# A change to a kernel

A Trainium2 kernel in raw Bass. Each change is traced through the code before it is run; then its result is given, and at the end why.

## The inputs

From the reference program:

~~~python
D_MODEL = 2048
BATCH = 1
SEQ = 256
DEPTH = 2
N_MIXERS = 2
N_MOBA = (DEPTH + 1) // 2
N_RET = DEPTH // 2
MOBA_HEAD_DIM = 128
MOBA_HEADS = D_MODEL // MOBA_HEAD_DIM
MOBA_BLOCK = 256
MOBA_TOPK = 3
MOBA_Q_CHUNK = 32
ROPE_THETA = 10000.0
RET_HEADS = max(4, D_MODEL // 256)
RET_QK_DIM = D_MODEL // RET_HEADS
RET_V_DIM = 2 * D_MODEL // RET_HEADS
RET_CHUNK = 256
GN_EPS = 1e-5
FFN_DIM = 256 * ((8 * D_MODEL // 3 + 255) // 256)
CONV_WIDTH = 3
LN_EPS = 1e-5
DEEPNORM_ALPHA = (2 * DEPTH) ** 0.25
DEEPNORM_BETA = (8 * DEPTH) ** -0.25
PAD_MULT = math.lcm(MOBA_BLOCK, RET_CHUNK, MOBA_Q_CHUNK)
kernel_name = "moba_retnet_convffn_deepnorm_hybrid"
_drawn_inputs = setup_inputs
def setup_inputs(seed: int = 0) -> dict:
    key = jax.random.key(seed)
    ks = jax.random.split(key, 14)
    D, F = D_MODEL, FFN_DIM
    nrm = lambda k, shape, scale: jax.random.normal(k, shape, jnp.float32) * scale
    return {
        "x": nrm(ks[0], (BATCH, SEQ, D), 1.0),
        "moba_wqkv": nrm(ks[1], (N_MOBA, D, 3 * D), D ** -0.5),
        "moba_wo": nrm(ks[2], (N_MOBA, D, D), D ** -0.5 * DEEPNORM_BETA),
        "ret_wq": nrm(ks[3], (N_RET, D, RET_HEADS * RET_QK_DIM), D ** -0.5),
        "ret_wk": nrm(ks[4], (N_RET, D, RET_HEADS * RET_QK_DIM), D ** -0.5),
        "ret_wv": nrm(ks[5], (N_RET, D, RET_HEADS * RET_V_DIM), D ** -0.5),
        "ret_wg": nrm(ks[6], (N_RET, D, RET_HEADS * RET_V_DIM), D ** -0.5),
        "ret_wo": nrm(ks[7], (N_RET, RET_HEADS * RET_V_DIM, D),
                      (RET_HEADS * RET_V_DIM) ** -0.5 * DEEPNORM_BETA),
        "ffn_w_in": nrm(ks[8], (DEPTH, D, 2 * F), D ** -0.5),
        "ffn_conv_w": nrm(ks[9], (DEPTH, CONV_WIDTH, 2 * F), CONV_WIDTH ** -0.5),
        "ffn_conv_b": nrm(ks[10], (DEPTH, 2 * F), 0.01),
        "ffn_w_out": nrm(ks[11], (DEPTH, F, D), F ** -0.5 * DEEPNORM_BETA),
        "ln_g": 1.0 + nrm(ks[12], (DEPTH, 2, D), 0.02),
        "ln_b": nrm(ks[13], (DEPTH, 2, D), 0.02),
    }
def setup_inputs(seed=0):
    import zlib
    import numpy as np
    out = dict(_drawn_inputs(seed))
    spreads = {}
    factors = {'ffn_conv_b': 8.0}
    for name, (base, spread) in spreads.items():
        noise = np.random.default_rng([zlib.crc32(name.encode()), seed]).standard_normal(out[name].shape)
        drawn = base * np.exp(spread * noise) if base else spread * noise
        out[name] = __import__('jax').numpy.asarray(drawn.astype(out[name].dtype))
    for name, factor in factors.items():
        out[name] = (out[name] * factor).astype(out[name].dtype)
    return out
~~~

## The kernel

This version passes the check below. Parts that the changes do not touch are left out, as marked.

~~~python
from contextlib import ExitStack
import concourse.bass as bass
import numpy as np
from concourse import mybir
F32 = mybir.dt.float32
F32R = mybir.dt.float32r
ALU = mybir.AluOpType
ACT = mybir.ActivationFunctionType
AX_X = mybir.AxisListType.X
P = 128
D = 2048
SEQ = 256
DEPTH = 2
TT = SEQ // P
KT = D // P
COLS = 512
CK = 2
CHUNK = CK * COLS
RING = 4
HEADS = D // P
GROUP = COLS // P
GROUPS = HEADS // GROUP
RHEADS = 8
RDK = D // RHEADS
F = 256 * ((8 * D // 3 + 255) // 256)
FT = F // P
FSTEPS = F // COLS
NBLK = D // COLS
ALPHA = float((2 * DEPTH) ** 0.25)
EPS = 1e-5
NEG = -3.0e38
PIECE = CK * P
PIECES = D // PIECE
# ... lines 34 to 37 left out
X_LOADS = [slice(0, PIECE), slice(PIECE, COLS)] + [slice(c, c + COLS) for c in range(COLS, D, COLS)]
STORES = [(0, slice(c, c + COLS)) for c in range(0, D, COLS)] + [
    (1, slice(c, c + COLS)) for c in range(0, D - COLS, COLS)] + [
    (1, slice(c, c + PIECE)) for c in range(D - COLS, D, PIECE)]
TOKENS, FEATURES = (0, 0), (32, 48)
SLOT = CHUNK + 64
AHEAD = 4
FIRST_DONE = [None, 1, 2, 3, 4]
XCH = KT // CK
RCH = 2 * D // P // CK
HCH = FT // CK
XQ, RQ = XCH // RING, RCH // RING
OQ = 2 * HCH // RING
Q_ATTN = 0
Q_ATTN_LOOP = Q_ATTN + XQ
Q_WO = Q_ATTN_LOOP + GROUPS * 3 * XQ - XQ
Q_FFN0 = Q_WO + NBLK * XQ + 1
Q_OUT0 = Q_FFN0 + 2 * FSTEPS * XQ - 1
Q_RET = Q_OUT0 + NBLK // 2 * OQ + 1
Q_RET_LOOP = Q_RET + 1
Q_RWO = Q_RET_LOOP + RHEADS * 3 * XQ - XQ
Q_FFN1 = Q_RWO + NBLK * RQ + 1
Q_OUT1 = Q_FFN1 + 2 * FSTEPS * XQ - 1
TURNS = Q_OUT1 + NBLK // 2 * OQ
EARLY_FROM = [None, (Q_WO + 2 * XQ, XCH), (Q_OUT0 + OQ, HCH + 12), (Q_RWO + 3 * RQ, RCH - 2 * RING),
              (Q_OUT1 + OQ, HCH + 6)]
LAST_CHUNK = [None, 2 * XCH, 2 * HCH, RCH, 2 * HCH - RING]
N_WO = GROUPS
N_FFN0 = N_WO + NBLK // 2
N_OUT0 = N_FFN0 + FSTEPS
N_RET = N_OUT0 + NBLK // 2
N_RWO = N_RET + RHEADS
N_FFN1 = N_RWO + NBLK // 2
N_OUT1 = N_FFN1 + FSTEPS
NB_OUT0 = N_WO + NBLK // 2
NB_RET = NB_OUT0 + NBLK // 2
NB_RWO = NB_RET + RHEADS
NB_OUT1 = NB_RWO + NBLK // 2
NC_FFN0 = GROUPS
NC_RET = NC_FFN0 + FSTEPS
NC_FFN1 = NC_RET + RHEADS
NEXT_TURN = [None, Q_FFN0, Q_RET, Q_FFN1, TURNS]
B_USED = [None, NB_OUT0, NB_RET, NB_OUT1, NB_OUT1 + NBLK // 2]
PART_BEFORE = [None, 0, NORMS, 2 * NORMS, 3 * NORMS]
UNIT_COLS = [(t, slice(n * COLS, (n + 1) * COLS)) for t, n in UNITS]
def position(i, early):
    return i if early is None or i < early else i + min((i - early) // 2, RING)
def early_position(stage, s):
    turn, first = EARLY_FROM[stage]
    return RING * turn + first + 3 * s + 2
def build_trunk(nc, x, weights, attn_tab, causal, ident_in, ret_tab, decay_tab, conv_in, ln_g, ln_b, out):
    with ExitStack() as ctx:
        def sb(name, shape, dt=F32):
            return ctx.enter_context(nc.sbuf_tensor(name, shape, dt))
        def sem(name):
            return ctx.enter_context(nc.semaphore(name))
        h = sb("h", [P, TT, D])
        x_parts = sb("x_parts", [P, KT, 2, SEQ], F32R)
        x_hi, x_lo = x_parts[:, :, 0], x_parts[:, :, 1]
        x_parts_at = nc.sbuf_base - 4 * KT * 2 * SEQ
        raw = sb("raw", [P, RING, CK, COLS])
        w_hi = sb("w_hi", [P, RING, SLOT], F32R)
# ... lines 100 to 106 stand in the diff
        gn_stats = sb("gn_stats", [P, TT, 6])
        gn_mv = sb("gn_mv", [P, TT, 2])
        gn_ve = sb("gn_ve", [P, TT])
        gn_rstd = sb("gn_rstd", [P, TT])
        neg_half = sb("neg_half", [P, TT])
        eps_tile = sb("eps_tile", [P, TT])
        row_max = sb("row_max", [P, TT])
        neg_max = sb("neg_max", [P, 2, TT])
        row_sum = sb("row_sum", [P, 2, TT])
        row_inv = sb("row_inv", [P, 2, TT])
        word = 4
        idle_tile = sb("idle_tile", [P, 3 * P], F32R)
        sb("align", [P, 32])
        arena = sb("arena", [P, 2 * FT * SEQ])
        arena_at = nc.sbuf_base - word * 2 * FT * SEQ
        side = sb("side", [P, 2 * D])
        side_at = nc.sbuf_base - word * 2 * D
        def views(start, *parts):
            size = word * (2 * FT * SEQ if start == arena_at else 2 * D)
            got, at = [], 0
            for name, shape, dt in parts:
                got.append(nc.alloc_sbuf_tensor_at(name, shape, dt, offset=start + at))
# ... lines 129 to 131 left out
        ln_gain, ln_bias = views(side_at, ("ln_gain", [P, D], F32), ("ln_bias", [P, D], F32))
        conv_u, conv_g, conv_v = views(side_at, ("conv_u", [P, 4, SEQ], F32), ("conv_g", [P, 4, SEQ], F32),
                                       ("conv_v", [P, 4, SEQ], F32))
        gate_tok = nc.alloc_sbuf_tensor_at("gate_tok", [P, TT, COLS], F32, offset=side_at + 2 * word * 4 * SEQ)
        rot_a, rot_b, decay_sb = views(side_at, ("rot_a", [P, 4, SEQ], F32), ("rot_b", [P, 4, SEQ], F32),
                                       ("decay_sb", [P, RHEADS, SEQ], F32))
        o_hi, o_lo, q_t, k_t, v_sb, arot_a, arot_b, acos, asin, mask, probs, probs_t = views(
            arena_at, ("o_hi", [P, HEADS, SEQ], F32R), ("o_lo", [P, HEADS, SEQ], F32R),
            ("q_t", [P, GROUP, SEQ], F32), ("k_t", [P, GROUP, SEQ], F32), ("v_sb", [P, TT, COLS], F32),
# ... lines 141 to 143 left out
        hid_hi, hid_lo = views(arena_at, ("hid_hi", [P, FT, SEQ], F32R), ("hid_lo", [P, FT, SEQ], F32R))
        y_hi, y_lo, qk_r, rv_hi, rv_lo, gate, gy, s_t, rcos, rsin = views(
            arena_at, ("y_hi", [P, 2 * KT, SEQ], F32R), ("y_lo", [P, 2 * KT, SEQ], F32R),
            ("qk_r", [P, 2, 2, SEQ], F32), ("rv_hi", [P, TT, COLS], F32R), ("rv_lo", [P, TT, COLS], F32R), ("gate", [P, TT, COLS], F32),
            ("gy", [P, TT, COLS], F32), ("s_t", [P, 3 * P], F32), ("rcos", [P, SEQ], F32),
            ("rsin", [P, SEQ], F32))
        s_hi, s_lo = views(side_at, ("s_hi", [P, 3 * P], F32R), ("s_lo", [P, 3 * P], F32R))
        def early_views(stage, hi_at, lo_at, start=arena_at):
            return [nc.alloc_sbuf_tensor_at(f"early_{n}{stage}", [P, RING, CK, COLS], F32R, offset=start + at)
# ... lines 153 to 156 left out
        acc_ab, acc_cm = [ctx.enter_context(nc.psum_tensor(n, [P, 4, COLS], F32)) for n in ("acc_ab", "acc_cm")]
        acc_a, acc_b, acc_c, mid = acc_ab[:, 0:2], acc_ab[:, 2:4], acc_cm[:, 0:2], acc_cm[:, 2:4]
        def parts(s, place):
            return [w[:, s, at:at + CHUNK].rearrange("p (k n) -> p k n", k=CK)
                    for w, at in zip((w_hi, w_lo), place)]
        def by_feature(acc):
            return acc.rearrange("p b (f n) -> p (b f) n", n=SEQ)
        def x_bank(p):
            return by_feature((mid, acc_c)[p // 2 % 2])[:, 2 * (p % 2):2 * (p % 2) + 2]
        def unit_bank(u):
            return (mid, acc_c)[u // 2 % 2][:, u % 2].rearrange("p (f n) -> p f n", n=P)
# ... lines 168 to 173 left out
        x_in = [sem(f"x_in{q}") for q in range(len(X_LOADS))]
        raw_in = [sem(f"raw_in{s}") for s in range(RING)]
        tables_in = sem("tables_in")
        conv_par_in = sem("conv_par_in")
        ident_in_sem = sem("ident_in_sem")
        ret_tables_in = sem("ret_tables_in")
        ln_params_in = sem("ln_params_in")
        out_stored = sem("out_stored")
        hi_ready = sem("hi_ready")
        lo_ready = sem("lo_ready")
        products = sem("products")
        first_tile = sem("first_tile")
        a_free, b_free, c_free = sem("a_free"), sem("b_free"), sem("c_free")
        x_turned, x_hi_done, x_ready = sem("x_turned"), sem("x_hi_done"), sem("x_ready")
        arot_part, arot_done = sem("arot_part"), sem("arot_done")
        scores, masked, maxed, neg_maxed = sem("scores"), sem("masked"), sem("maxed"), sem("neg_maxed")
        exps, inverted, normed = sem("exps"), sem("inverted"), sem("normed")
        p_turned, p_copied, o_done, o_hi_done, o_ready = (
            sem("p_turned"), sem("p_copied"), sem("o_done"), sem("o_hi_done"), sem("o_ready"))
        gate_turned = sem("gate_turned")
        conv_copied, conv_start, conv_tap, gelu_done, gated, hid_hi_done, hid_ready = (
            sem("conv_copied"), sem("conv_start"), sem("conv_tap"), sem("gelu_done"), sem("gated"), sem("hid_hi_done"),
            sem("hid_ready"))
        summed, ln_stat, ln_mean, ln_eps, ln_scale, ln_part, ln_done = (
            sem("summed"), sem("ln_stat"), sem("ln_mean"), sem("ln_eps"), sem("ln_scale"),
            sem("ln_part"), sem("ln_done"))
        rrot_part, rrot_done, rscores, decayed, y_done, gn_stat, gn_mean, gn_eps, gn_scale, gn_done = (
            sem("rrot_part"), sem("rrot_done"), sem("rscores"), sem("decayed"), sem("y_done"),
            sem("gn_stat"), sem("gn_mean"), sem("gn_eps"), sem("gn_scale"), sem("gn_done"))
        y_gated, y_turned, y_hi_done, y_ready = (
            sem("y_gated"), sem("y_turned"), sem("y_hi_done"), sem("y_ready"))
        half0_in, half0_hi, half0_ready = sem("half0_in"), sem("half0_hi"), sem("half0_ready")
# ... lines 206 to 211 stand in the diff
            engine.wait_ge(ln_done, NORMS * 3 + i + 1)
            engine.dma_start(out[t * P:(t + 1) * P, cols], h[:, t, cols]).then_inc(out_stored, 16)
        @block.sync
        def _(sp):
            def load(s, chunk):
                sp.dma_start(raw[:, s], weights[chunk]).then_inc(raw_in[s], 16)
            def load_x(q):
                c = X_LOADS[q]
                sp.dma_start(h[:, :, c], x[:, c].rearrange("(t p) n -> p t n", p=P)).then_inc(x_in[q], 16)
            def load_half(k, signal):
                sp.dma_start(raw[:, 0, k], weights[0, :, k]).then_inc(signal, 16)
            load_half(0, half0_in)
            load_x(0)
            load_half(1, raw_in[0])
            load_x(1)
            load(1, 1)
            load_x(2)
            load(2, 2)
            load_x(3)
            load(3, 3)
            load_x(4)
            with sp.Fori(0, TURNS - 1) as i:
                for s in range(RING):
                    sp.wait_ge(lo_ready, RING * i + (s + 1))
                    sp.dma_start(raw[:, s], weights[bass.ds(RING * i + (RING + s), 1)].rearrange(
                        "a p k n -> p (a k) n")).then_inc(raw_in[s], 16)
            for i in range(0, len(STORES), 2):
# ... lines 239 to 248 stand in the diff
                    pe.matmul(o, xh[:, kt + k, c], wl[:, k], start=False, stop=False, skip_group_check=True)
                    done = pe.matmul(o, xl[:, kt + k, c], wh[:, k], start=False, stop=True,
                                     skip_group_check=True)
                return done
            def multiply_feature(acc, slot, k, xh, xl, kt, first):
                wh, wl = parts(slot, FEATURES)
                for f in range(4):
                    o = by_feature(acc)[:, f]
                    c = slice(f * P, (f + 1) * P)
                    pe.matmul(o, wh[:, k, c], xh[:, kt, :], start=first and f % 2 == 0, stop=False,
                              skip_group_check=True)
                    pe.matmul(o, wh[:, k, c], xl[:, kt, :], start=False, stop=False, skip_group_check=True)
                    last = pe.matmul(o, wl[:, k, c], xh[:, kt, :], start=False, stop=True, skip_group_check=True)
                return last
            def multiply(acc, count, s, xh, xl, kt, feature_major, first, counts=1):
                pe.wait_ge(lo_ready, count)
                if feature_major:
                    for k in range(CK):
                        last = multiply_feature(acc, s, k, xh, xl, kt + k, first and k == 0)
                else:
                    for t in range(TT):
                        last = multiply_tile(acc, t, parts(s, TOKENS), xh, xl, kt, first)
                last.then_inc(products, counts)
            def product(turn, chunks, acc, free, used, xh, xl, feature_major, slots={}, ready=None, at=0,
                        early_at=None, held=None, first=0):
                if free is not None:
                    pe.wait_ge(free, used)
                hold = 0 if held is None else RING
                def count(s):
                    return RING * turn + position(at + s, early_at) + 1
                def counts(s):
                    return position(at + s + 1, early_at) - position(at + s, early_at)
                for s in range(chunks - hold):
                    if ready is not None:
                        pe.wait_ge(ready[0], ready[1](s))
                    multiply(acc, count(s), (at + s) % RING, xh, xl, CK * (first + s), feature_major,
                             first + s == 0, counts(s))
                    for step in slots.get(s, ()):
                        step()
                if hold:
                    for s in range(chunks - hold, chunks):
                        pe.wait_ge(lo_ready, count(s))
                        done = multiply_tile(acc, 0, parts((at + s) % RING, TOKENS), xh, xl, CK * s, False)
                    done.then_inc(first_tile, 1)
                    for s in range(chunks - hold, chunks):
                        multiply_tile(acc, 1, parts((at + s) % RING, TOKENS), xh, xl, CK * s,
                                      False).then_inc(products, counts(s))
                        for step in held.get(chunks - s, ()):
                            step()
            def last_product(turn, used):
                eh, el = early[4]
                split = HCH - 2 * RING
                def count(s):
# ... lines 302 to 315 stand in the diff
                pe.wait_ge(lo_ready, RING * turn + (s % RING + 1))
                wh, wl = parts(s % RING, FEATURES)
                for k in range(CK):
                    for f in range(4):
                        c = slice(f * P, (f + 1) * P)
                        pe.matmul(acc[:, f], wh[:, k, c],
                                  x_parts[:, CK * s + k].rearrange("p a n -> p (a n)"),
                                  start=s == 0 and k == 0, stop=False, skip_group_check=True)
                        last = pe.matmul(acc[:, f, SEQ:2 * SEQ], wl[:, k, c], x_hi[:, CK * s + k, :],
                                         start=False, stop=True, skip_group_check=True)
                last.then_inc(products, 1)
            def wide_product(turn, acc, free, used, slots={}):
                pe.wait_ge(free, used)
                for s in range(XCH):
                    wide_multiply(acc, turn + s // RING, s)
                    for step in slots.get(s, ()):
                        step()
            def turn_tile(p, f, o):
                for t in range(TT):
                    k = CK * p + f
                    last = pe.transpose(o[:, t * P:(t + 1) * P], h[:, t, k * P:(k + 1) * P], ident[:])
                return last
            def turn_piece(p):
                pe.wait_ge(x_in[1 if p == 1 else 1 + p * PIECE // COLS], 16)
                if p >= 4:
                    pe.wait_ge(x_ready, p - 3)
                for f in range(CK):
                    last = turn_tile(p, f, x_bank(p)[:, f])
                last.then_inc(x_turned, 1)
            def idle_matmuls(count):
                for _ in range(count):
                    pe.matmul(acc_b[:, 1, 0:3 * P], idle_tile[:, 0:P], idle_tile[:], start=True, stop=True,
                              skip_group_check=True)
            def first_product():
# ... lines 350 to 353 left out
                turn_tile(0, 0, acc_b[:, 0]).then_inc(tile0_turned, 1)
# ... lines 355 to 360 left out
                pe.wait_ge(lo_ready, 1)
                pe.wait_ge(x_ready, 1)
                multiply_feature(acc_a, 0, 1, x_hi, x_lo, 1, False).then_inc(products, 1)
                turn_piece(2)
                slots = {s: [lambda p=s + 3: turn_piece(p)] for s in range(PIECES - 3)}
                product(Q_ATTN, XCH - 1, acc_a, None, None, x_hi, x_lo, True, slots, x_tiles(0), at=1, first=1)
            def turn_unit(stage, u):
# ... lines 368 to 371 left out
                for f in range(4):
                    last = pe.transpose(unit_bank(u)[:, f], h[:, t, n * COLS + f * P:n * COLS + (f + 1) * P],
                                        ident[:])
                last.then_inc(x_turned, 1)
            def held_units(stage):
                return {2: [lambda: turn_unit(stage, 0)], 1: [lambda: turn_unit(stage, 1)]}
            def early_product(stage, turn, used):
                turns = {(0, 2): 2, (0, 3): 3, (1, 1): 4, (1, 2): 5}
                eh, el = early[stage]
                pe.wait_ge(a_free, used)
                pe.wait_ge(lo_ready, early_position(stage, RING - 1) + 1)
                for t in range(TT):
                    for s in range(RING):
                        pe.wait_ge(x_ready, PIECES * stage + TT * t + s // 2 + 1)
                        multiply_tile(acc_a, t, (eh[:, s], el[:, s]), x_hi, x_lo, CK * s, s == 0)
                        if (t, s) in turns:
                            turn_unit(stage, turns[t, s])
                for s in range(RING):
                    kt = CK * (RING + s)
                    pe.wait_ge(lo_ready, RING * turn + s + 1)
                    for t in range(TT):
                        pe.wait_ge(x_ready, PIECES * stage + 4 + s // 2 * TT + t + 1)
                        last = multiply_tile(acc_a, t, parts(s, TOKENS), x_hi, x_lo, kt, False)
                        if s == 1 and t == 0:
                            turn_unit(stage, 7)
                    last.then_inc(products, 1)
# ... lines 398 to 404 left out
            def head_turn(g, i, free=None, count=None):
                hd = GROUP * g + i
                pe.wait_ge(normed, TT * hd + TT)
                if free is not None:
                    pe.wait_ge(free, count)
                for c in range(3):
                    last = pe.transpose(mid[:, 1, c * P:(c + 1) * P], probs[:, i % 2, c * P:(c + 1) * P], ident[:])
                last.then_inc(p_turned, 1)
            def head_values(g, i, free, count):
                hd = GROUP * g + i
                pe.wait_ge(p_copied, hd + 1)
                pe.wait_ge(c_free, g + 1)
                pe.wait_ge(free, count)
                c = slice(i * P, (i + 1) * P)
# ... lines 419 to 422 left out
            def group(g):
                turn = Q_ATTN_LOOP + 3 * XQ * g
                product(turn, XCH, acc_b, None, None, x_hi, x_lo, True)
                product(turn + XQ, XCH, acc_c, None, None, x_hi, x_lo, False, {
# ... lines 427 to 441 left out
            product(Q_WO + XQ, XCH, acc_b, b_free, N_WO, o_hi, o_lo, False)
            product(Q_WO + 2 * XQ, XCH, acc_a, a_free, N_WO + 1, o_hi, o_lo, False)
            product(Q_WO + 2 * XQ, XCH, acc_b, b_free, N_WO + 1, o_hi, o_lo, False, at=XCH, early_at=EARLY_FROM[1][1],
                    held=held_units(1))
            def ffn(layer, q_in, n_in, nc_in, q_out, n_out, nb_out, last):
                stage = 2 * layer + 1
                early_product(stage, q_in, n_in)
                def turn_gate():
                    pe.wait_ge(conv_copied, 2 * FSTEPS * layer + 1)
                    for f in range(4):
                        for t in range(TT):
                            done = pe.transpose(by_feature(acc_b)[:, f, t * P:(t + 1) * P],
                                                gate_tok[:, t, f * P:(f + 1) * P], ident[:])
                    done.then_inc(gate_turned, 1)
                wide_product(q_in + 1, acc_cm, c_free, nc_in, {0: [turn_gate]})
# ... lines 457 to 472 left out
            def retention_scores(hd):
                pe.wait_ge(rrot_done, 2 * hd + 2)
                for m in range(TT):
                    for d in range(2):
                        last = pe.matmul(mid[:, 0, m * SEQ:SEQ + m * P], qk_r[:, 1, d, m * P:(m + 1) * P],
                                         qk_r[:, 0, d, m * P:SEQ], start=d == 0, stop=d == 1,
                                         skip_group_check=True)
                last.then_inc(rscores, 1)
            def retention_values(hd):
                pe.wait_ge(s_ready, hd + 1)
                pe.wait_ge(a_free, N_RET + hd + 1)
                for o, c, t, first in ((1, 0, 0, True), (0, 1, 0, True), (0, 2, 1, False)):
# ... lines 485 to 487 left out
                    last = pe.matmul(mid[:, o], s_lo[:, c], rv_hi[:, t], start=False, stop=True,
                                     skip_group_check=True)
                last.then_inc(y_done, 1)
            def retention_turn(hd):
                pe.wait_ge(y_gated, hd + 1)
                o = by_feature(mid)
                for f in range(4):
                    for t in range(TT):
                        last = pe.transpose(o[:, f, t * P:(t + 1) * P], gy[:, t, f * P:(f + 1) * P], ident[:])
                last.then_inc(y_turned, 1)
# ... lines 498 to 516 left out
        def _(act):
            def copy(o, i):
                return act.activation(o, i, ACT.Copy)
            def round_chunk(turn, at, slot, place):
                act.wait_ge(raw_in[at % RING], 16 * (turn + at // RING) + 16)
                copy(parts(slot, place)[0], raw[:, at % RING]).then_inc(hi_ready, 1)
            def stream(turn, chunks, slots={}, behind={}, place=TOKENS, then=TOKENS, at=0, early_at=None):
                for s in range(chunks):
                    act.wait_ge(products, RING * turn + position(at + s, early_at) + 1)
# ... lines 526 to 538 left out
            def load_ln_params(stage, n):
                c = slice(n * COLS, (n + 1) * COLS)
                act.dma_start(ln_gain[:, c], ln_g[stage - 1, c].partition_broadcast(P)).then_inc(ln_params_in, 16)
                act.dma_start(ln_bias[:, c], ln_b[stage - 1, c].partition_broadcast(P)).then_inc(ln_params_in, 16)
            def ln_slots(stage, first):
                return {first + 2 * n: [lambda n=n: load_ln_params(stage, n)] for n in range(NBLK)}
            def round_x(p):
                act.wait_ge(x_turned, p + 1)
                copy(x_hi[:, CK * p:CK * p + CK], x_bank(p)).then_inc(x_hi_done, 1)
# ... lines 548 to 553 left out
            def early_stream(stage, turn, last):
                units = {1: [0], 2: [1], 3: [2, 3, 4, 5]}
                for s in range(RING):
                    held = LAST_CHUNK[stage] - RING + s
                    act.wait_ge(products, RING * EARLY_FROM[stage][0] + position(held, EARLY_FROM[stage][1]) + 1)
# ... lines 559 to 565 left out
            copy(parts(0, FEATURES)[0][:, 0], raw[:, 0, 0]).then_inc(half0_hi, 1)
            act.wait_ge(tile0_turned, 1)
            copy(x_hi[:, 0], acc_b[:, 0, 0:SEQ]).then_inc(tile0_hi, 1)
# ... lines 569 to 571 left out
            copy(parts(0, FEATURES)[0][:, 1], raw[:, 0, 1]).then_inc(hi_ready, 1)
# ... lines 573 to 585 left out
            def values_copy(dst, acc, free):
                copy(dst[:], acc).then_inc(free, 1)
# ... lines 588 to 618 left out
            def conv_first_part(acc):
                copy(conv_u[:], acc[:, :, 0:SEQ]).then_inc(conv_copied, 1)
# ... lines 621 to 627 left out
            def ffn(layer, q_in, n_in, nc_in, q_out, last):
# ... lines 629 to 632 left out
                def gate_feature():
                    act.wait_ge(gate_turned, layer + 1)
                    copy(conv_u[:], by_feature(acc_b)).then_inc(a_free, 1)
                def gate_start(i):
                    conv_last_tap(layer, 4 * i, a_free, n_in + i, conv_g)
                def gelu(i):
                    act.wait_ge(conv_tap, 16 * (FSTEPS * layer + i) + 8)
# ... lines 640 to 642 left out
                def round_hidden(i):
                    act.wait_ge(gated, FSTEPS * layer + i + 1)
                    copy(hid_hi[:, bass.ds(4 * i, 4), :], conv_v[:]).then_inc(hid_hi_done, 1)
# ... lines 646 to 661 left out
                def hidden_done():
                    act.wait_ge(hid_ready, FSTEPS * (layer + 1))
# ... lines 664 to 676 left out
            def make_gate():
                act.activation(gate[:], acc_c, ACT.Silu).then_inc(c_free, 1)
# ... lines 679 to 707 left out
        def _(pool):
            def ln_rsqrt(n):
                for t in range(TT):
                    pool.wait_ge(ln_mean, TT * n + t + 1)
                    pool.tensor_tensor(ln_ve[:, t:t + 1], ln_mv[:, t, 1:2], eps_tile[:, t:t + 1],
                                       ALU.add).then_inc(ln_eps, 1)
# ... lines 714 to 722 left out
            with pool.Fori(0, RHEADS) as hd:
                pool.wait_ge(gn_mean, TT * hd + TT)
                pool.tensor_tensor(gn_ve[:], gn_mv[:, :, 1], eps_tile[:], ALU.add).then_inc(gn_eps, 1)
# ... lines 726 to 730 left out
        def _(dve):
            def split_chunk(turn, at, slot, place):
                dve.wait_ge(hi_ready, RING * turn + at + 1)
                wh, wl = parts(slot, place)
                dve.tensor_tensor(wl, raw[:, at % RING], wh.bitcast(F32), ALU.subtract).then_inc(lo_ready, 1)
            def stream(turn, chunks, slots={}, behind={}, place=TOKENS, then=TOKENS, at=0, early_at=None):
                for s in range(chunks):
                    dve.wait_ge(products, RING * turn + position(at + s, early_at) + 1)
                    for step in slots.get(s, ()):
                        step()
                    split_chunk(turn, position(at + s + RING, early_at), (at + s) % RING,
                                place if s + RING < chunks else then)
                    for step in behind.get(s, ()):
                        step()
            def split_early(stage, s):
                at = early_position(stage, s)
                dve.wait_ge(hi_ready, at + 1)
                eh, el = early[stage]
                dve.tensor_tensor(el[:, s], raw[:, at % RING], eh[:, s].bitcast(F32),
                                  ALU.subtract).then_inc(lo_ready, 1)
            def early_slots(stage, at):
                return {EARLY_FROM[stage][1] - at + 2 * s + 1 - RING: [lambda s=s: split_early(stage, s)]
                        for s in range(RING)}
            def low_x(p):
                dve.wait_ge(x_hi_done, p + 1)
                c = slice(CK * p, CK * p + CK)
                dve.tensor_tensor(x_lo[:, c], x_bank(p), x_hi[:, c].bitcast(F32),
                                  ALU.subtract).then_inc(x_ready, 1)
            def low_unit(stage, u):
                t, n = UNITS[u]
                dve.wait_ge(x_hi_done, PIECES * stage + u + 1)
                k, c = slice(4 * n, 4 * n + 4), slice(t * P, (t + 1) * P)
                dve.tensor_tensor(x_lo[:, k, c], unit_bank(u), x_hi[:, k, c].bitcast(F32),
                                  ALU.subtract).then_inc(x_ready, 1)
            def low_part(o, a, hi, signal):
                dve.tensor_tensor(o, a, hi.bitcast(F32), ALU.subtract).then_inc(signal, 1)
            wh, wl = parts(0, FEATURES)
            dve.wait_ge(half0_hi, 1)
            low_part(wl[:, 0], raw[:, 0, 0], wh[:, 0], half0_ready)
            dve.wait_ge(tile0_hi, 1)
            low_part(x_lo[:, 0], acc_b[:, 0, 0:SEQ], x_hi[:, 0], tile0_ready)
# ... lines 772 to 774 left out
            low_part(wl[:, 1], raw[:, 0, 1], wh[:, 1], lo_ready)
# ... lines 776 to 778 left out
            def rotate(occ, acc, free, used, dst):
                if isinstance(occ, int) and occ == 0:
                    dve.wait_ge(tables_in, 48)
                p4 = by_feature(acc)
                cb = acos[:].unsqueeze(1).broadcast_to([P, GROUP, SEQ])
                sb_ = asin[:].unsqueeze(1).broadcast_to([P, GROUP, SEQ])
                dve.tensor_tensor(arot_a[:], p4, cb, ALU.mult).then_inc(arot_part, 1)
                dve.tensor_tensor(arot_b[0:64], p4[64:128], sb_[64:128], ALU.mult).then_inc(arot_part, 1)
                dve.tensor_tensor(arot_b[64:128], p4[0:64], sb_[0:64], ALU.mult).then_inc(free, 1)
                dve.wait_ge(arot_part, 2 * occ + 2)
                dve.wait_ge(free, used + 1)
                dve.tensor_tensor(dst[:], arot_a[:], arot_b[:], ALU.add).then_inc(arot_done, 1)
            def head_max(g, i):
# ... lines 792 to 794 left out
                dve.tensor_tensor(both, both, mask[:].unsqueeze(1).broadcast_to([P, 2, P]),
                                  ALU.add).then_inc(masked, 1)
# ... lines 797 to 800 left out
                dve.tensor_scalar(neg_max[:, i % 2], row_max[:], -float(P) ** -0.5, None,
                                  ALU.mult).then_inc(neg_maxed, 1)
            def head_norm(g, i):
# ... lines 804 to 807 left out
                for t, c in ((0, slice(0, P)), (1, slice(P, 3 * P))):
                    dve.tensor_scalar(probs[:, i % 2, c], probs[:, i % 2, c], row_inv[:, i % 2, t:t + 1], None,
                                      ALU.mult).then_inc(normed, 1)
# ... lines 811 to 815 left out
            def group(g, then):
                turn = Q_ATTN_LOOP + 3 * XQ * g
                stream(turn, XCH, {
                    XCH - 1: [lambda: rotate(2 * g + 1, acc_b, b_free, g, k_t)]}, place=FEATURES, then=TOKENS)
# ... lines 820 to 827 left out
                        2: [lambda: head_max(g, 3)],
                        3: [lambda: head_norm(g, 3), lambda: head_low(g, 2)],
                        5: [lambda: head_low(g, 3)]}
            def residual(stage, n, acc, free, used):
                occ = NBLK * (stage - 1) + n
                for t, (signal) in ((0, summed), (1, free)):
                    c = h[:, t, bass.ds(COLS * n, COLS)]
                    dve.scalar_tensor_tensor(out=c, in0=c, scalar=ALPHA, in1=acc[:, t], op0=ALU.mult,
                                             op1=ALU.add).then_inc(signal, 1)
                dve.wait_ge(summed, occ + 1)
                dve.wait_ge(free, used + 1)
                for t in range(TT):
                    dve.bn_stats(ln_stats[:, t, bass.ds(n, 1), :].rearrange("p a s -> p (a s)"),
                                 h[:, t, bass.ds(COLS * n, COLS)]).then_inc(ln_stat, 1)
            def last_residual(stage, t, done, count, wait=True):
                c = slice(D - COLS, D)
                dve.wait_ge(done, count)
                dve.scalar_tensor_tensor(out=h[:, t, c], in0=h[:, t, c], scalar=ALPHA, in1=acc_b[:, t],
                                         op0=ALU.mult, op1=ALU.add).then_inc(b_free if t else summed, 1)
                if t == 0:
                    dve.wait_ge(summed, NBLK * stage)
                else:
# ... lines 850 to 856 stand in the diff
                dve.scalar_tensor_tensor(out=h[:, t, c], in0=h[:, t, c], scalar=ln_mv[:, t, 0:1],
                                         in1=ln_gain[:, c], op0=ALU.subtract, op1=ALU.mult).then_inc(ln_part, 1)
            def scale_shift(stage, part, t, c):
                dve.wait_ge(ln_part, PART_BEFORE[stage] + part + 1)
                if c.start == 0:
                    dve.wait_ge(ln_scale, TT * (stage - 1) + t + 1)
                dve.scalar_tensor_tensor(out=h[:, t, c], in0=h[:, t, c], scalar=ln_rstd[:, t:t + 1],
                                         in1=ln_bias[:, c], op0=ALU.mult, op1=ALU.add).then_inc(ln_done, 1)
            def layer_norm(stage, turn):
                def middle(u):
                    center(stage, u, *UNIT_COLS[u])
                def scaled(u):
                    scale_shift(stage, CENTERED.index(u), *UNIT_COLS[u])
                def low(u):
                    low_unit(stage, u)
                dve.wait_ge(ln_params_in, 32 * NBLK * stage)
                last_residual(stage, 0, first_tile, FIRST_DONE[stage])
                middle(0)
                middle(1)
                scaled(0)
                scaled(1)
                middle(4)
                low(0)
                last_residual(stage, 1, products, RING * turn, wait=False)
                low(1)
                dve.wait_ge(ln_mean, TT * stage)
                middle(2)
                middle(3)
                scaled(2)
                scaled(3)
                low(2)
                split_chunk(turn, 0, 0, TOKENS)
                low(3)
                middle(5)
                scaled(4)
                middle(6)
                scaled(5)
                low(4)
                split_chunk(turn, 1, 1, TOKENS)
                low(5)
                middle(7)
                scaled(6)
                scaled(7)
                split_chunk(turn, 2, 2, TOKENS)
                low(6)
                low(7)
# ... lines 903 to 916 stand in the diff
                   place=FEATURES, then=FEATURES)
            with dve.Fori(0, GROUPS - 1) as g:
                tail = group(g, FEATURES)
                tail[XCH - 1] = [lambda: rotate(2 * g + 2, acc_a, a_free, g + 1, q_t)]
                stream(Q_ATTN_LOOP + 2 * XQ + 3 * XQ * g, XCH, tail, place=FEATURES, then=FEATURES)
            tail = group(GROUPS - 1, TOKENS)
            tail[XCH - 1] = [lambda: residual(1, 0, acc_a, a_free, N_WO)]
            stream(Q_WO, XCH, tail)
            stream(Q_WO + XQ, XCH, {XCH - 1: [lambda: residual(1, 1, acc_b, b_free, N_WO)]})
            stream(Q_WO + 2 * XQ, 2 * XCH - RING, {XCH - 1: [lambda: residual(1, 2, acc_a, a_free, N_WO + 1)]},
                   early_slots(1, 0), early_at=EARLY_FROM[1][1])
            layer_norm(1, Q_FFN0)
            def conv_sum(acc, occ, free):
                dve.wait_ge(conv_copied, occ + 1)
                dve.tensor_tensor(conv_u[:], acc[:, :, SEQ:2 * SEQ], conv_u[:], ALU.add).then_inc(free, 1)
            def conv_taps(layer, occ, feature, dst):
                for column, shift in ((2, 1), (1, 2)):
                    for f in range(4):
                        par = conv_par[:, layer, bass.ds(feature + f, 1), column:column + 1]
                        if shift == 1:
                            dve.wait_ge(conv_start, 4 * occ + f + 1)
                        else:
                            dve.wait_ge(conv_tap, 8 * occ + f + 1)
                        dve.scalar_tensor_tensor(out=dst[:, f, shift:SEQ], in0=conv_u[:, f, 0:SEQ - shift],
                                                 scalar=par.rearrange("p a b -> p (a b)"), in1=dst[:, f, shift:SEQ],
                                                 op0=ALU.mult, op1=ALU.add).then_inc(conv_tap, 1)
            def ffn(layer, q_in, n_in, nc_in, q_out, n_out, nb_out, last):
                def gate_taps(i):
                    conv_taps(layer, 2 * (FSTEPS * layer + i), 4 * i, conv_g)
                def value_taps(i):
                    n = FSTEPS * layer + i
# ... lines 948 to 950 left out
                    dve.tensor_tensor(conv_v[:], conv_v[:], conv_g[:], ALU.mult).then_inc(gated, 1)
                def low_hidden(i):
                    n = FSTEPS * layer + i
                    dve.wait_ge(hid_hi_done, n + 1)
                    c = bass.ds(4 * i, 4)
                    dve.tensor_tensor(hid_lo[:, c, :], conv_v[:], hid_hi[:, c, :].bitcast(F32),
                                      ALU.subtract).then_inc(hid_ready, 1)
                def gate_sum(i):
                    return {XCH - 1: [lambda: conv_sum(acc_ab, 2 * (FSTEPS * layer + i), a_free)]}
                def value_block(i):
                    return {1: [lambda: gate_taps(i)],
                            XCH - 1: [lambda: conv_sum(acc_cm, 2 * (FSTEPS * layer + i) + 1, c_free)]}
# ... lines 963 to 965 left out
                stream(q_in + 1, XCH, {2: [lambda: gate_taps(0)], XCH - 1: [
                    lambda: conv_sum(acc_cm, 2 * FSTEPS * layer + 1, c_free)]}, place=FEATURES, then=FEATURES)
                stream(q_in + 1 + XQ, XCH, merged(behind_value(0), gate_sum(1)), place=FEATURES, then=FEATURES)
                with dve.Fori(0, FSTEPS - 2) as i:
# ... lines 970 to 973 left out
                stream(q_out - XQ, XCH, value_block(FSTEPS - 1), place=FEATURES, then=TOKENS)
                stage = 2 * layer + 2
                stream(q_out, HCH, merged(behind_value(FSTEPS - 1), {
                    HCH - 1: [lambda: residual(stage, 0, acc_a, a_free, n_out)]}))
                stream(q_out, HCH, {HCH - 1: [lambda: residual(stage, 1, acc_b, b_free, nb_out)]}, at=HCH)
                stream(q_out + OQ, HCH, {HCH - 1: [lambda: residual(stage, 2, acc_a, a_free, n_out + 1)]})
                if last:
                    stream(q_out + OQ, HCH - 2 * RING, behind=early_slots(4, HCH), at=HCH, early_at=EARLY_FROM[4][1])
                    last_layer_norm(stage)
                else:
                    stream(q_out + OQ, HCH - RING, behind=early_slots(2, HCH), at=HCH, early_at=EARLY_FROM[2][1])
                    layer_norm(stage, Q_RET)
            ffn(0, Q_FFN0, N_FFN0, NC_FFN0, Q_OUT0, N_OUT0, NB_OUT0, False)
            def rotate_qk(hd):
                if isinstance(hd, int) and hd == 0:
                    dve.wait_ge(ret_tables_in, 48)
                p4 = by_feature(acc_b)
                dve.tensor_tensor(rot_a[:], p4, rcos[:].unsqueeze(1).broadcast_to([P, 4, SEQ]),
                                  ALU.mult).then_inc(rrot_part, 1)
                dve.tensor_tensor(rot_b[:], p4, rsin[:].unsqueeze(1).broadcast_to([P, 4, SEQ]),
                                  ALU.mult).then_inc(b_free, 1)
                dve.wait_ge(rrot_part, hd + 1)
                dve.wait_ge(b_free, NB_RET + hd + 1)
# ... lines 997 to 999 left out
                dve.tensor_tensor(qk_r[:, :, 1], b[:, :, 0], a[:, :, 1], ALU.add).then_inc(rrot_done, 1)
            def decay_scores(hd):
                dve.wait_ge(rscores, hd + 1)
                for c in (slice(0, SEQ), slice(SEQ, 3 * P)):
                    width = c.stop - c.start
                    dve.scalar_tensor_tensor(
                        out=s_t[:, c], in0=mid[:, 0, c], scalar=float(RDK) ** -0.5,
                        in1=decay_sb[:, bass.ds(hd, 1), 0:width].rearrange("p a n -> p (a n)"),
                        op0=ALU.mult, op1=ALU.mult).then_inc(decayed, 1)
# ... lines 1009 to 1014 left out
            def group_stats(hd):
                dve.wait_ge(y_done, hd + 1)
                for t in range(TT):
                    dve.bn_stats(gn_stats[:, t], mid[:, 1 - t, :]).then_inc(gn_stat, 1)
                dve.wait_ge(gn_stat, TT * hd + TT)
            def group_mean(hd):
                for t in range(TT):
                    dve.bn_aggr(gn_mv[:, t], gn_stats[:, t]).then_inc(gn_mean, 1)
            def group_norm(hd):
                dve.wait_ge(gn_scale, hd + 1)
                for t in range(TT):
                    dve.tensor_scalar(gy[:, t], mid[:, 1 - t, :], gn_mv[:, t, 0:1], gn_rstd[:, t:t + 1],
                                      ALU.subtract, ALU.mult).then_inc(gn_done, 1)
            def gate_y(hd):
                dve.wait_ge(gn_done, TT * hd + TT)
                dve.wait_ge(c_free, NC_RET + hd + 1)
                dve.tensor_tensor(gy[:], gy[:], gate[:], ALU.mult).then_inc(y_gated, 1)
# ... lines 1032 to 1036 left out
            def retention_head(hd):
                turn = Q_RET_LOOP + 3 * XQ * hd
                stream(turn, XCH, {XCH - 1: [lambda: rotate_qk(hd)]}, place=FEATURES, then=TOKENS)
# ... lines 1040 to 1053 left out
            for n in range(1, NBLK - 1):
                stream(Q_RWO + n * RQ, RCH, {RCH - 1: [
                    lambda: residual(3, n, (acc_a, acc_b)[n % 2], (a_free, b_free)[n % 2],
                                     (N_RWO, NB_RWO)[n % 2] + n // 2)]})
            stream(Q_RWO + 3 * RQ, RCH - RING, behind=early_slots(3, 0), early_at=EARLY_FROM[3][1])
            layer_norm(3, Q_FFN1)
            ffn(1, Q_FFN1, N_FFN1, NC_FFN1, Q_OUT1, N_OUT1, NB_OUT1, True)
def column_blocks(w):
    rows, cols = w.shape
    return w.reshape(rows // (CK * P), CK, P, cols // COLS, COLS).transpose(3, 0, 2, 1, 4)
def weight_stream(inp):
# ... lines 1065 to 1082 left out
    parts = []
# ... lines 1084 to 1090 left out
    split = HCH - 2 * RING
    last = w_out[1][NBLK - 1]
    parts += with_early(list(w_out[1][:NBLK - 1]) + [last[:split], last[split + RING:]], 4, last[split:split + RING])
    return np.ascontiguousarray(np.concatenate(parts, axis=0))
# ... lines 1095 to 1128 left out
~~~

## The check

Each version is built for the chip and then run in the instruction-level simulator with its race detector on. The run must end, and the outputs must be finite and agree with the reference within bounds. A version can fail by a data race, a semaphore race, a deadlock, NaN or inf, wrong values, a read of memory that it has not written, or a refusal by the build. The simulator fills memory that was never written with NaN and refuses most reads of bytes that still belong to an earlier tile.

## Change 1, to the kernel above

~~~diff
--- before.py
+++ after.py
@@ -100,7 +100,7 @@
         w_lo = sb("w_lo", [P, RING, SLOT], F32R)
         conv_par = sb("conv_par", [P, DEPTH, 2 * FT, 4])
         ident = sb("ident", [P, P])
-        ln_stats = sb("ln_stats", [P, TT, NBLK, 6])
+        ln_stats = sb("ln_stats", [P, TT, NBLK + 1, 6])
         ln_mv = sb("ln_mv", [P, TT, 2])
         ln_ve = sb("ln_ve", [P, TT])
         ln_rstd = sb("ln_rstd", [P, TT])
@@ -206,6 +206,7 @@
         tile0_turned, tile0_hi, tile0_ready = sem("tile0_turned"), sem("tile0_hi"), sem("tile0_ready")
         rv_rounded, s_rounded, s_ready = sem("rv_rounded"), sem("s_rounded"), sem("s_ready")
         half_set, idle_set = sem("half_set"), sem("idle_set")
+        first_half, half_summed = sem("first_half"), sem("half_summed")
         block = ctx.enter_context(nc.Block())
         def store(engine, i):
             t, cols = STORES[i]
@@ -239,10 +240,10 @@
                 store(sp, i)
         @block.tensor
         def _(pe):
-            def multiply_tile(acc, t, weight_parts, xh, xl, kt, first):
-                o = acc[:, t]
+            def multiply_tile(acc, t, weight_parts, xh, xl, kt, first, cols=slice(0, COLS)):
+                o = acc[:, t, cols]
                 c = slice(t * P, (t + 1) * P)
-                wh, wl = weight_parts
+                wh, wl = [w[:, :, cols] for w in weight_parts]
                 for k in range(CK):
                     pe.matmul(o, xh[:, kt + k, c], wh[:, k], start=first and k == 0, stop=False,
                               skip_group_check=True)
@@ -302,14 +303,15 @@
                     return RING * turn + position(HCH + s, EARLY_FROM[4][1]) + 1
                 product(turn, split, acc_b, b_free, used, hid_hi, hid_lo, False, at=HCH, early_at=EARLY_FROM[4][1])
                 pe.wait_ge(lo_ready, early_position(4, RING - 1) + 1)
-                for t in range(TT):
+                for t, cols, signal, step in ((0, slice(0, COLS), first_tile, 1), (1, slice(0, COLS // 2), first_half, 1),
+                                              (1, slice(COLS // 2, COLS), products, RING)):
                     for s in range(RING):
-                        done = multiply_tile(acc_b, t, (eh[:, s], el[:, s]), hid_hi, hid_lo, CK * (split + s), False)
+                        done = multiply_tile(acc_b, t, (eh[:, s], el[:, s]), hid_hi, hid_lo, CK * (split + s), False, cols)
                     for s in range(RING):
                         pe.wait_ge(lo_ready, count(split + s))
                         done = multiply_tile(acc_b, t, parts((HCH + split + s) % RING, TOKENS), hid_hi, hid_lo,
-                                             CK * (split + RING + s), False)
-                    done.then_inc((first_tile, products)[t], (1, RING)[t])
+                                             CK * (split + RING + s), False, cols)
+                    done.then_inc(signal, step)
             def x_tiles(stage):
                 return (x_ready, lambda s: PIECES * stage + s + 2)
             def wide_multiply(acc, turn, s):
@@ -850,7 +852,7 @@
                     dve.wait_ge(b_free, B_USED[stage])
                 dve.bn_stats(ln_stats[:, t, NBLK - 1], h[:, t, c]).then_inc(ln_stat, 1)
                 dve.wait_ge(ln_stat, TT * NBLK * stage - 1 + t)
-                dve.bn_aggr(ln_mv[:, t], ln_stats[:, t].rearrange("p a s -> p (a s)")).then_inc(ln_mean, 1)
+                dve.bn_aggr(ln_mv[:, t], ln_stats[:, t, 0:NBLK].rearrange("p a s -> p (a s)")).then_inc(ln_mean, 1)
                 if wait:
                     dve.wait_ge(ln_mean, TT * (stage - 1) + t + 1)
             def center(stage, i, t, c):
@@ -903,14 +905,29 @@
                 split_chunk(turn, 3, 3, TOKENS)
             def last_layer_norm(stage):
                 dve.wait_ge(ln_params_in, 32 * NBLK * stage)
-                for t, (done, count) in ((0, (first_tile, FIRST_DONE[stage])), (1, (products, RING * TURNS))):
+                def normalise(t):
                     mine = [i for i in range(len(STORES)) if STORES[i][0] == t]
-                    last_residual(stage, t, done, count)
                     center(stage, mine[0], *STORES[mine[0]])
                     for i in mine:
                         if i + 1 in mine:
                             center(stage, i + 1, *STORES[i + 1])
                         scale_shift(stage, i, *STORES[i])
+                def half_residual(n, done, count):
+                    c = slice(D - COLS + n * COLS // 2, D - COLS + (n + 1) * COLS // 2)
+                    dve.wait_ge(done, count)
+                    dve.scalar_tensor_tensor(out=h[:, 1, c], in0=h[:, 1, c], scalar=ALPHA,
+                                             in1=acc_b[:, 1, n * COLS // 2:(n + 1) * COLS // 2],
+                                             op0=ALU.mult, op1=ALU.add).then_inc(half_summed, 1)
+                    dve.wait_ge(half_summed, n + 1)
+                    dve.bn_stats(ln_stats[:, 1, NBLK - 1 + n], h[:, 1, c]).then_inc(ln_stat, 1)
+                last_residual(stage, 0, first_tile, FIRST_DONE[stage])
+                normalise(0)
+                half_residual(0, first_half, 1)
+                half_residual(1, products, RING * TURNS)
+                dve.wait_ge(ln_stat, TT * NBLK * stage + 1)
+                dve.bn_aggr(ln_mv[:, 1], ln_stats[:, 1].rearrange("p a s -> p (a s)")).then_inc(ln_mean, 1)
+                dve.wait_ge(ln_mean, TT * stage)
+                normalise(1)
             def x_slots():
                 return {s: [lambda p=AHEAD + s: low_x(p)] for s in range(PIECES - AHEAD)}
             stream(Q_ATTN, XCH, {XCH - 1: [lambda: rotate(0, acc_a, a_free, 0, q_t)]}, behind=x_slots(),
~~~

### Trace

1. The diff, hunk by hunk.
- Hunk 1: `ln_stats` grows to `[P, TT, NBLK + 1, 6]`, that is [128, 2, 5, 6].
- Hunk 2: new semaphores `first_half` and `half_summed`.
- Hunk 3: `multiply_tile` gains `cols`, slicing `acc[:, t, cols]` and both weight parts.
- Hunk 4: `last_product` runs three passes: tile 0 over all columns (`first_tile`), tile 1 columns 0:256 (`first_half`), tile 1 columns 256:512 (`products` += RING). All write `acc_b`.
- Hunk 5: `bn_aggr` in `last_residual` reads `ln_stats[:, t, 0:NBLK]`.
- Hunk 6: `last_layer_norm` replaces `last_residual(stage, 1, ...)` by two `half_residual` calls, which read `acc_b[:, 1]`, write `h[:, 1, 1536:2048]` and stats slots 3 and 4, and then a `bn_aggr` over 5 slots.

2. Constants. D = 2048, NBLK = 4, F = 5632, FT = 44, HCH = 22, `split` = 14, RING = 4, CK = 2, stage = 4. `acc_ab` is [P, 4, 512] fp32, four banks of 2 KiB. `acc_b = acc_ab[:, 2:4]`, so `acc_b[:, 0]` is bank 2 of that tensor and `acc_b[:, 1]` is bank 3. Each is exactly one bank on all 128 partitions.

3. Hunks 1 and 2, space. `ln_stats` grows by 2 × 6 × 4 = 48 bytes per partition. The offsets `arena_at` and `side_at` come from `nc.sbuf_base` after their own allocation, so they move with it. The two new semaphores are a small addition against the 256 on the core, of which some are reserved. The full SBUF total is not formed here.

4. Hunk 3. `parts` gives [P, CK, 512] per weight and `eh[:, s]` is also [P, CK, COLS]. So `w[:, :, cols]` is [P, 2, 256] and `wh[:, k]` is [P, 256], matching `o` of 256 columns. With the default `cols`, every older caller sees the same operands as before.

5. Does splitting the columns break the accumulation? `product(turn, split, acc_b, ...)` starts each bank with `start=first and k == 0` at s = 0 and writes all 512 columns, so every written-bit in both banks is set. The new passes give `first` = False, so no bank's bits are cleared. Columns 0:256 receive kt 28..43 in pass 2, and columns 256:512 receive the same kt in pass 3. Each column therefore gets all 44 k-tiles once.

6. Are weight slots refilled between pass 2 and pass 3? Both passes read slots `(22 + 14 + s) % 4` = 0..3 and the early buffers. The slots are rewritten only behind a wait on `products`, and the last `products` increment of RING still sits on the final matmul of pass 3. The total of `products` remains `RING * TURNS`. The repeated `lo_ready` waits are already met on the second and third pass.

7. Hunk 5. `ln_stats[:, t, 0:4]` is 24 contiguous words, so the rearrange merges. In stages 1 to 3, and for tile 0 of stage 4, slots 0..3 are written by `residual` and `last_residual`. The unwritten slot 4 is excluded by the slice, so no unwritten byte is read there.

8. Semaphore counts in hunk 6.
- `ln_stat`: each stage adds 8, so stage 4 starts at 24. Three `residual` calls bring it to 30. `last_residual(4, 0)` brings 31 and waits for 2·4·4 − 1 + 0 = 31. The halves bring 32 and 33, and the wait is `TT * NBLK * stage + 1` = 33, which needs both.
- Slots read by the new `bn_aggr`: 0..2 from `residual`, 3 and 4 from `half_residual(0)` and `(1)`. All five are written before count 33.
- `ln_mean`: 7 after tile 0, 8 after the new `bn_aggr`, and the wait is `TT * stage` = 8. The Pool wait `TT * n + t + 1` = 8 for n = 3, t = 1 is met by the same increment.
- `half_summed`: waits at 1 and 2, each directly after its own increment, ordering the write of `h` before `bn_stats`.
- `first_half`: one increment and one wait for 1.

9. What goes with the removed `last_residual(4, 1)`? Its `b_free` increment and its wait on `B_USED[4]` both go. No printed PE wait needs that last `b_free` value, since `last_product` is the final use of `acc_b`. Any wait in the omitted lines cannot be checked.

10. Aggregation of unequal groups. Tile 1 now has three 512-wide groups and two 256-wide ones. Whether `bn_aggr` weights them by count, the Trainium skill does not say. Any such error would appear after `half_residual(0)`, so it is later than the point examined next.

11. Does the DVE read bank 3 while the PE still writes it? The DVE line is `dve.wait_ge(done, count)` with `first_half`, 1, then `in1=acc_b[:, 1, 0:256]`. The PE increments `first_half` on the last matmul of pass 2. It then goes straight into pass 3: 8 chunks × 2 k × 3 = 48 matmuls into `acc_b[:, 1, 256:512]`. The only PE waits in pass 3 are on `lo_ready` at counts already reached. Nothing makes the PE wait on `half_summed`, and nothing makes the DVE read wait on the final `products` count. That wait comes only in `half_residual(1)`, after the first read.

12. The bytes are disjoint: 0..1023 are read and 1024..2047 are written in each partition. They lie in one bank, and both accesses cover all four quadrants. The Trainium skill, page "PSUM — Partial Sum Buffer", states that two engines on the same bank and quadrant collide even on disjoint columns. It adds that the hardware does not arbitrate, and that guarding must be by bank, not by address. In the earlier version the DVE read bank 2 on `first_tile` while the PE wrote bank 3, which are different banks. The read of bank 3 waited for `RING * TURNS`, when all PE writes were done. The change removes that separation.

13. Could timing hide it? `normalise(0)` runs 8 DVE operations first, so the DVE may arrive late on some schedule. No semaphore ties them to pass 3, though: their waits are on `ln_part`, `ln_scale` and `ln_mean`, which descend from `first_tile`, before pass 2. The read and the 48 writes remain unordered whatever the timing.

14. Weighing. Counts, slot coverage, accumulation bits and weight-slot reuse all close in steps 4 to 9. The unordered pair in steps 11 to 13, a DVE read of `acc_b[:, 1, 0:256]` against PE writes to `acc_b[:, 1, 256:512]` in the same bank, exists on every schedule. It comes before the possible weighting error of step 10. The run is expected to stop there with a PSUM bank conflict, reported as a data race. The remaining chance of a pass lies in the detector judging by bytes or by actual overlap in time.

Verdict before the run: it fails with a data race (chance of passing: 22 in 100).

### Result

The version failed with a data race.

~~~text
PsumBankConflict: PSUM bank conflict (core 0): DVE READ(acc_ab) and the earlier PE WRITE(acc_ab) both use PSUM bank 3, partitions 0-31, and nothing orders them: the earlier instruction is PE instruction #14288 and engine DVE is only synchronized with PE instructions through #14264.
Prior Instruction I-7936 :  PE Matmult out=[dt.float32@acc_ab_set+1792:[[2048, 128], [1, 256]]] in=[dt.float32r@early_hi4_90_set+3840:[[4096, 128], [1, 256]], dt.float32r@hid_lo_71_set+9088:[[11264, 128], [1, 128]]] start_tensor_calc=False stop_tensor_calc=True tile_size=(128, 128) tile_position=(0, 0) 
Current Instruction I-13432 : DVE TensorScalarPtr wait:S[first_half]>=1 out=[dt.float32@h_set+3584:[[4096, 128], [1, 256]]] in=[dt.float32@h_set+3584:[[4096, 128], [1, 256]], 1.4142135623730951, dt.float32@acc_ab_set+1536:[[2048, 128], [1, 256]]] op0=AluOpType.mult reverse0=False op1=AluOpType.add reverse1=False apply_transpose=False is_tensor_scalar_addr=False is_scalar_tensor_tensor=True is_tensor_tensor_scan=False negate_second_output=False  update:S[half_summed]++1
~~~

## Trying a fix

Steps 11 and 12 found this fault. The message's DVE TensorScalarPtr waits on `first_half` and reads `acc_ab_set+1536`, while PE #14288 writes `+1792`. Both are in bank 3, and DVE is synchronized with PE only through #14264. Pass 3 needs another bank.

~~~diff
--- before.py
+++ after.py
@@ -304,11 +304,14 @@
                 product(turn, split, acc_b, b_free, used, hid_hi, hid_lo, False, at=HCH, early_at=EARLY_FROM[4][1])
                 pe.wait_ge(lo_ready, early_position(4, RING - 1) + 1)
-                for t, cols, signal, step in ((0, slice(0, COLS), first_tile, 1), (1, slice(0, COLS // 2), first_half, 1),
-                                              (1, slice(COLS // 2, COLS), products, RING)):
+                pe.wait_ge(c_free, NC_FFN1 + FSTEPS)
+                for acc, t, cols, signal, step in ((acc_b, 0, slice(0, COLS), first_tile, 1),
+                                                   (acc_b, 1, slice(0, COLS // 2), first_half, 1),
+                                                   (acc_c, 1, slice(COLS // 2, COLS), products, RING)):
                     for s in range(RING):
-                        done = multiply_tile(acc_b, t, (eh[:, s], el[:, s]), hid_hi, hid_lo, CK * (split + s), False, cols)
+                        done = multiply_tile(acc, t, (eh[:, s], el[:, s]), hid_hi, hid_lo, CK * (split + s),
+                                             acc is acc_c and s == 0, cols)
                     for s in range(RING):
                         pe.wait_ge(lo_ready, count(split + s))
-                        done = multiply_tile(acc_b, t, parts((HCH + split + s) % RING, TOKENS), hid_hi, hid_lo,
+                        done = multiply_tile(acc, t, parts((HCH + split + s) % RING, TOKENS), hid_hi, hid_lo,
                                              CK * (split + RING + s), False, cols)
                     done.then_inc(signal, step)
@@ -916,7 +919,11 @@
                     c = slice(D - COLS + n * COLS // 2, D - COLS + (n + 1) * COLS // 2)
                     dve.wait_ge(done, count)
-                    dve.scalar_tensor_tensor(out=h[:, 1, c], in0=h[:, 1, c], scalar=ALPHA,
-                                             in1=acc_b[:, 1, n * COLS // 2:(n + 1) * COLS // 2],
-                                             op0=ALU.mult, op1=ALU.add).then_inc(half_summed, 1)
+                    if n == 0:
+                        both = slice(D - COLS, D)
+                        dve.scalar_tensor_tensor(out=h[:, 1, both], in0=h[:, 1, both], scalar=ALPHA,
+                                                 in1=acc_b[:, 1], op0=ALU.mult, op1=ALU.add).then_inc(half_summed, 1)
+                    else:
+                        dve.tensor_tensor(h[:, 1, c], h[:, 1, c], acc_c[:, 1, COLS // 2:COLS],
+                                          ALU.add).then_inc(half_summed, 1)
                     dve.wait_ge(half_summed, n + 1)
                     dve.bn_stats(ln_stats[:, 1, NBLK - 1 + n], h[:, 1, c]).then_inc(ln_stat, 1)
~~~

Pass 3 now opens a sum in `acc_c[:, 1]`, so bank 3 has no PE write after `first_half`. `acc_b[:, 1, 256:512]` keeps k-tiles 0 to 27, and the final add supplies 28 to 43. The `c_free` wait is 23 + 11 = 34, which the last `conv_sum` on `acc_cm` should reach, though some increments lie in left-out lines. The weighting of unequal groups in `bn_aggr` remains the main risk; a pass is likely. Chance of passing: 84 in 100.

The patched version passed the check.

The run confirms that giving pass 3 its own bank removes the conflict, that the `c_free` wait is met and that the outputs stay within bounds; the patched version was not run on a chip. The patch cures the fault. The overlap of the first half with pass 3 is kept. It gives up the single sum for columns 256:512, now formed in two adds. The `c_free` total of 34 rested partly on left-out lines, as the forecast says.

## Why change 1 failed

The rule that decides the case is in the Trainium skill, page "PSUM — Partial Sum Buffer": two engines may not use one bank and quadrant at once, even on disjoint columns. Before the change, the read of `acc_b[:, 1]` waited for `products` at `RING * TURNS`, after the last PE write to its bank.

By the same page, a chip on which the two accesses overlap raises `PSUM_COLLISION` and the read can return wrong data (not run).

The trace in hindsight. The trace's verdict was right. Step 11 found the unordered pair and step 12 supplied the bank rule.

Step 13 is false in one detail: "their waits are on `ln_part`, `ln_scale` and `ln_mean`". `normalise(0)` waits only on `ln_part` and `ln_scale`; the `ln_mean` wait closes `last_residual`.

The result settles step 14's doubt: between two engines in PSUM the detector judges by bank and quadrant and by ordering, not by bytes. Step 10's five-slot `bn_aggr` over unequal groups remains in the patched version, so it stays within bounds in the simulator; on the chip it is not run.

Step 6 (ScalarE refills of `w_hi`), step 8 ("n = 3" for the Pool) and step 13 (the source of `ln_scale`) rested on left-out lines.

To carry over. When a change splits a matmul output by columns so that another engine can read the first part early, work out the PSUM bank of each part. If the reader's semaphore fires before the last PE write to that same bank and quadrant, and no other wait orders that write and the read, disjoint columns do not protect it.
